# A change to a kernel

A Trainium2 kernel in Tile for eight cores. Each change is traced through the code before it is run; then its result is given, and at the end why.

## The inputs

From the reference program:

~~~python
D_MODEL = 1024
BATCH = 1
SEQ = 2048
DEPTH = 1
DEC_BATCH = 1
DEC_SEQ = 512
PAST_LEN = 128
MIX_WIDTH = D_MODEL
RET_WIDTH = MIX_WIDTH // 2
RET_HEADS = 4
RET_DK = RET_WIDTH // RET_HEADS
RET_DV = RET_WIDTH // RET_HEADS
RET_CHUNK = 128
MLA_HEADS = 8
MLA_D_NOPE = 64
MLA_D_ROPE = 32
MLA_D_V = (MIX_WIDTH - RET_WIDTH) // MLA_HEADS
MLA_Q_LORA = D_MODEL // 4
MLA_KV_LORA = D_MODEL // 8
MLA_BLOCK_Q = 128
N_EXPERTS = 16
EXPERT_FF = D_MODEL
EC_CAPACITY_FACTOR = 2
ROPE_BASE = 10000.0
LN_EPS = 1e-5
RMS_EPS = 1e-6
DN_ALPHA = (2.0 * DEPTH) ** 0.25
DN_BETA = (8.0 * DEPTH) ** -0.25
IN_COLS = 4 * RET_WIDTH + MLA_Q_LORA + MLA_KV_LORA + MLA_D_ROPE
kernel_name = "hymba_retnet_mla_ec_moe_encoder"
_drawn_inputs = setup_float32
def setup_float32(seed: int = 0) -> dict:
    key = jax.random.key(0)
    ks = jax.random.split(key, 24)
    f32 = jnp.float32
    nrm = lambda k, shape, scale: jax.random.normal(k, shape, f32) * scale
    decay_base = jnp.asarray(np.log(2.0 ** (5 + np.arange(RET_HEADS)) - 1.0), f32)
    return {
        "x_prompt": nrm(ks[0], (BATCH, SEQ, D_MODEL), 1.0),
        "x_sample": nrm(ks[1], (DEC_BATCH, DEC_SEQ, D_MODEL), 1.0),
        "w_in": nrm(ks[2], (DEPTH, D_MODEL, IN_COLS), D_MODEL ** -0.5),
        "ret_decay_fwd": decay_base[None] + nrm(ks[3], (DEPTH, RET_HEADS), 0.1),
        "ret_decay_bwd": decay_base[None] + nrm(ks[4], (DEPTH, RET_HEADS), 0.1),
        "ret_gn_w": 1.0 + nrm(ks[5], (DEPTH, RET_WIDTH), 0.01),
        "mla_q_norm_w": 1.0 + nrm(ks[6], (DEPTH, MLA_Q_LORA), 0.01),
        "mla_w_uq": nrm(ks[7], (DEPTH, MLA_Q_LORA, MLA_HEADS * (MLA_D_NOPE + MLA_D_ROPE)), MLA_Q_LORA ** -0.5),
        "mla_kv_norm_w": 1.0 + nrm(ks[8], (DEPTH, MLA_KV_LORA), 0.01),
        "mla_w_ukv": nrm(ks[9], (DEPTH, MLA_KV_LORA, MLA_HEADS * (MLA_D_NOPE + MLA_D_V)), MLA_KV_LORA ** -0.5),
        "mla_out_norm_w": 1.0 + nrm(ks[10], (DEPTH, MLA_HEADS * MLA_D_V), 0.01),
        "w_out": nrm(ks[11], (DEPTH, MIX_WIDTH, D_MODEL), MIX_WIDTH ** -0.5 * DN_BETA),
        "ln1_w": 1.0 + nrm(ks[12], (DEPTH, D_MODEL), 0.01),
        "ln1_b": nrm(ks[13], (DEPTH, D_MODEL), 0.01),
        "w_router": nrm(ks[14], (DEPTH, D_MODEL, N_EXPERTS), D_MODEL ** -0.5),
        "w_gate": nrm(ks[15], (DEPTH, N_EXPERTS, D_MODEL, EXPERT_FF), D_MODEL ** -0.5),
        "w_up": nrm(ks[16], (DEPTH, N_EXPERTS, D_MODEL, EXPERT_FF), D_MODEL ** -0.5),
        "w_down": nrm(ks[17], (DEPTH, N_EXPERTS, EXPERT_FF, D_MODEL), EXPERT_FF ** -0.5 * DN_BETA),
        "ln2_w": 1.0 + nrm(ks[18], (DEPTH, D_MODEL), 0.01),
        "ln2_b": nrm(ks[19], (DEPTH, D_MODEL), 0.01),
    }
def setup_float32(seed=0):
    import zlib
    import numpy as np
    out = dict(_drawn_inputs(seed))
    spreads = {}
    factors = {'ret_gn_w': 8.0,
     'mla_q_norm_w': 8.0,
     'mla_kv_norm_w': 7.296,
     'mla_out_norm_w': 8.0,
     'ln1_w': 4.835,
     'ln1_b': 5.082,
     'ln2_w': 5.783,
     'ln2_b': 5.681}
    for name, (base, spread) in spreads.items():
        noise = np.random.default_rng([zlib.crc32(name.encode()), seed]).standard_normal(out[name].shape)
        drawn = base * np.exp(spread * noise) if base else spread * noise
        out[name] = __import__('jax').numpy.asarray(drawn.astype(out[name].dtype))
    for name, factor in factors.items():
        out[name] = (out[name] * factor).astype(out[name].dtype)
    return out
def setup_inputs():
    return {k: jnp.asarray(v).astype(jnp.bfloat16) for k, v in setup_float32(0).items()}
~~~

## The kernel

This version passes the check below. Parts that the changes do not touch are left out, as marked.

~~~python
import math
import numpy as np
import concourse.bass as bass
from concourse import mybir
F32 = mybir.dt.float32
F16 = mybir.dt.float16
BF16 = mybir.dt.bfloat16
U32 = mybir.dt.uint32
ACTF = mybir.ActivationFunctionType
ALU = mybir.AluOpType
AX = mybir.AxisListType
GROUPS = [list(range(8))]
ALPHA = float(2.0 ** 0.25)
LN_EPS = 1e-5
RMS_EPS = 1e-6
ALL = ("core_a", "core_b", "hbm")
TN = (128, 128, 64)
TO = (0, 128, 256)
ROUNDS = 5
NF = (1, 2, 3, 3)
GAP = 10
def input_shard_spec():
    return {
        "x_prompt": (None, ALL, None),
        "x_sample": (None, ALL, None),
        "w_gate": (None, ALL, None, None),
        "w_up": (None, ALL, None, None),
        "w_down": (None, ALL, None, None),
    }
def _tables():
# ... lines 31 to 46 left out
    ropeQ = np.stack([np.tile(cq, (1, 8, 1)), np.tile(sq, (1, 8, 1))], axis=2).astype(np.float32)
    core = np.concatenate([ropeN.reshape(8, 128, -1), ropeK.reshape(8, 128, -1), ropeQ.reshape(8, 128, -1)], axis=2)
    j, R, i = np.meshgrid(np.arange(64), np.arange(8), np.arange(64), indexing="ij")
# ... lines 50 to 65 left out
    for c in range(24):
        vals[:, c, 0] = 2 * c if c < 16 else c - 16
        vals[:, c, 1] = np.arange(128)
    com = np.concatenate([np.maximum(dp, 0), np.maximum(-dp, 0), qi, kk.reshape(128, 4), vals.reshape(128, 48)], axis=1).astype(np.float32)
# ... lines 70 to 75 left out
def kernel(tc, ins, outs):
    nc = tc.nc
    V, S, P, T = nc.vector, nc.scalar, nc.gpsimd, nc.tensor
    core_np, com_np, h_np, ds_np = _tables()
    NCORE, NCOM = core_np.shape[2], com_np.shape[1]
# ... lines 81 to 83 left out
    h_d = nc.inline_tensor(h_np, name="tabh")
    pid = nc.sync.partition_id()
    xp_all = nc.dram_tensor("xp_all", [2048 * 1024], F16)
    xs_all = nc.dram_tensor("xs_all", [512 * 1024], F16)
    ym = [nc.dram_tensor(f"y_mine{c}", [2048 * 512], BF16) for c in range(2)]
    yms = nc.dram_tensor("y_mines", [512 * 1024], BF16)
    xp2 = xp_all[:].rearrange("(n d) -> n d", d=1024)
    xs2 = xs_all[:].rearrange("(n d) -> n d", d=1024)
    def bcast(*moves):
        with tc.collective(replica_groups=GROUPS, shared_outs=[m[0] for m in moves], sems=len(moves)) as cc:
            incs, trig = [], None
            for sem, (out, in_, kind, pattern) in zip(cc.sems, moves):
                n0 = len(tc.nc.cur_bb.bb.instructions)
                incs.append(cc.remote_dma_broadcast_einops(out, in_, remote_sem=sem, **{kind: pattern}))
                trig = [i for i in tc.nc.cur_bb.bb.instructions[n0:] if "Broadcast" in type(i).__name__][-1]
            for sem, inc, m in zip(cc.sems, incs, moves):
                cc.wait_inc(sem, inc, acquire=[m[0]])
        return trig
    def after(ins, mark):
        tc.add_manual_dep(ins, mark.name, mybir.DependencyInfo(mybir.DependencyClass.Sync, mybir.DependencyReason.DATA), reason="pacing")
    gp = tc.alloc_tile_pool(name="glob", bufs=1)
    psum = tc.alloc_tile_pool(name="psum", bufs=2, space=bass.MemoryType.PSUM)
    def pA():
        return psum.tile([128, 2, 512], F32, name="pA", tag="A", bufs=2)
    def pB(dt=F32):
        return psum.tile([128, 512 if dt == F32 else 1024], dt, name="pB", tag="B", bufs=2)
    def pO():
        return psum.tile([128, 512], F32, name="pO", tag="O", bufs=1)
    def pM(dt=F32):
        return psum.tile([128, 512 if dt == F32 else 1024], dt, name="pM", tag="M", bufs=1)
    vals = gp.tile([128, 24, 2], F32, name="vals")
    hh = gp.tile([128, 640], F16, name="hh")
    ident, utri, ones, iota = hh[:, 0:128], hh[:, 128:256], hh[:, 256:384], hh[:, 384:640]
    X = gp.tile([128, 3, 1024], BF16, name="X")
    lnw = gp.tile([128, 4, 1024], BF16, name="lnw")
    x1 = gp.tile([128, 3, 1024], F16, name="x1")
    wr = gp.tile([128, 8, 16], BF16, name="wr")
    identb = gp.tile([128, 128], BF16, name="identb")
    mp = tc.alloc_tile_pool(name="mix", bufs=1)
    pp = tc.alloc_tile_pool(name="proj", bufs=1, side="right")
    core = pp.tile([128, NCORE], F32, name="core")
    identf = pp.tile([128, 128], F32, name="identf")
    com = pp.tile([128, 1540], F32, name="com")
    dst_ = pp.tile([64, 1024], F32, name="dst")
    dec = mp.tile([128, 8], BF16, name="dec")
    ropeN = core[:, 0:384].rearrange("p (t c f) -> p t c f", t=3, c=2)
    ropeK = core[:, 384:576].rearrange("p (t c f) -> p t c f", t=3, c=2)
    ropeQ = core[:, 576:1216].rearrange("p (c f) -> p c f", c=2)
    f1, dsmp = dst_[:, 0:512], dst_[:, 512:1024]
    cexp = core[:, 1216:1232]
    cmask = core[:, 1232:1248]
    e1, dp = com[:, 0:512], com[:, 512:1024]
    qi = com[:, 1024:1536]
    kk = com[:, 1536:1540]
    def rrow(ap):
        return ap.partition_broadcast(128)
    nc.sync.dma_start(out=dec[:, 0:4], in_=rrow(ins["ret_decay_fwd"][0]))
    nc.sync.dma_start(out=dec[:, 4:8], in_=rrow(ins["ret_decay_bwd"][0]))
    nc.sync.dma_start(out=hh[:], in_=h_d[:, :])
    zt = gp.tile([128, 512], BF16, name="zt")
    V.memset(zt[:], 0.0)
    pw = pM()
    for _ in range(14):
        T.matmul(pw[:], lhsT=zt[:, 0:128], rhs=zt[:], start=True, stop=True)
    for t in range(2):
        nc.sync.dma_start(out=X[:, t, :], in_=ins["x_prompt"][0, 128 * t:128 * t + 128, :])
    nc.sync.dma_start(out=X[0:64, 2, :], in_=ins["x_sample"][0, :, :])
    win = pp.tile([128, 8, 2464], BF16, name="win")
    wv = ins["w_in"][0].rearrange("(k p) c -> p k c", p=128)
    nc.sync.dma_start(out=win[:, :, 2048:2464], in_=wv[:, :, 2048:2464])
    nc.sync.dma_start(out=core[:], in_=core_d[bass.ds(pid * 128, 128), :])
    nc.sync.dma_start(out=dst_[:], in_=ds_d[bass.ds(pid * 64, 64), :])
    wuq = pp.tile([128, 2, 768], BF16, name="wuq")
    nc.sync.dma_start(out=wuq[:], in_=ins["mla_w_uq"][0].rearrange("(k p) c -> p k c", p=128))
    wukv = pp.tile([128, 8, 128], BF16, name="wukv")
    nc.sync.dma_start(out=wukv[:], in_=ins["mla_w_ukv"][0].rearrange("p (h c) -> p h c", h=8))
    ncol = mp.tile([128, 8], BF16, name="ncol")
    nc.sync.dma_start(out=ncol[:, 0:2], in_=ins["mla_q_norm_w"][0].rearrange("(k p) -> p k", p=128), allow_slow_non_contiguous=True)
    nc.sync.dma_start(out=ncol[:, 2:3], in_=ins["mla_kv_norm_w"][0].rearrange("(k p) -> p k", p=128), allow_slow_non_contiguous=True)
    nc.sync.dma_start(out=ncol[:, 3:7], in_=ins["mla_out_norm_w"][0].rearrange("(k p) -> p k", p=128), allow_slow_non_contiguous=True)
    ncf = mp.tile([128, 8], F32, name="ncf")
    V.tensor_copy(ncf[:, 0:7], ncol[:, 0:7])
    for c in range(4):
        nc.sync.dma_start(out=win[:, :, 512 * c:512 * c + 512], in_=wv[:, :, 512 * c:512 * c + 512])
        if c == 1:
            nc.sync.dma_start(out=com[:], in_=com_d[:, 0:1540])
    nc.sync.dma_start(out=vals[:].rearrange("p c v -> p (c v)"), in_=com_d[:, 1540:1588])
    gnw = mp.tile([128, 512], BF16, name="gnw")
    nc.sync.dma_start(out=gnw[:], in_=rrow(ins["ret_gn_w"][0]))
    for i, n in enumerate(("ln1_w", "ln1_b", "ln2_w", "ln2_b")):
        nc.sync.dma_start(out=lnw[:, i, :], in_=rrow(ins[n][0]))
    nc.sync.dma_start(out=wr[:], in_=ins["w_router"][0].rearrange("(k p) e -> p k e", p=128))
    V.tensor_copy(identb[:], ident)
    V.tensor_copy(identf[:], ident)
    half = gp.tile([128, 8], F32, name="half")
    V.memset(half[:], -0.5)
    epsc = gp.tile([128, 2], F32, name="epsc")
    def rsqrt(out, in_, eps, tmp):
        n = in_.shape[0]
        P.tensor_scalar(tmp, in_, float(eps), None, op0=ALU.add)
        hv = half[0:n, 0:1]
        return P.tensor_tensor(out, tmp, hv.to_broadcast(list(in_.shape)) if list(in_.shape) != [n, 1] else hv, op=ALU.pow)
    xT = pp.tile([128, 8, 320], BF16, name="xT")
    for t in range(3):
        tn = TN[t]
        tp = pB(BF16)
        tpv = tp[:].rearrange("p (k n) -> p k n", k=8)
        for k in range(8):
            T.transpose(tpv[:, k, 0:tn], X[0:tn, t, 128 * k:128 * k + 128], identb[0:tn, 0:tn])
        V.tensor_copy(xT[:, :, TO[t]:TO[t] + tn], tpv[:, :, 0:tn])
    def proj(out, t, c0, c1):
        tn = TN[t]
        for k in range(8):
            T.matmul(out, lhsT=xT[:, k, TO[t]:TO[t] + tn], rhs=win[:, k, c0:c1], start=(k == 0), stop=(k == 7))
    qkn = pp.tile([128, 3, 2, 4, 2, 64], F16, name="qkn")
    gr = pp.tile([128, 3, 512], F16, name="gr")
    V.memset(gr[64:128, 2, :], 0.0)
    vn = mp.tile([128, 3, 512], F16, name="vn")
    g2 = mp.tile([128, 3, 512], F16, name="g2")
    qkT = mp.tile([128, 2, 4, 320], F16, name="qkT")
    qT, kT = qkT[:, 0], qkT[:, 1]
    sks = mp.tile([128, 768], F16, name="sks")
    P.memset(sks[:], 0.0)
    def ret_proj(t):
        tn, to = TN[t], TO[t]
        cosb = ropeN[0:tn, t, 0, :].unsqueeze(1).to_broadcast([tn, 8, 64])
        sinb = ropeN[0:tn, t, 1, :].unsqueeze(1).to_broadcast([tn, 8, 64])
# ... lines 211 to 216 left out
        ta = pp.tile([128, 8, 2, 64], F32, name="ta", bufs=1)
        tb = pp.tile([128, 8, 2, 64], F32, name="tb", bufs=1)
        for c in range(2):
            V.tensor_tensor(ta[0:tn, :, c, :], pqv[:, :, c, :], cosb, op=ALU.mult)
            V.tensor_tensor(tb[0:tn, :, c, :], pqv[:, :, 1 - c, :], sinb, op=ALU.mult)
        V.tensor_tensor(dst[:, :, 0, :], ta[0:tn, :, 0, :], tb[0:tn, :, 0, :], op=ALU.subtract)
        V.tensor_tensor(dst[:, :, 1, :], ta[0:tn, :, 1, :], tb[0:tn, :, 1, :], op=ALU.add)
        pv = pA()
        for c in range(2):
# ... lines 226 to 229 left out
    def ret_tr(t):
        tn, to = TN[t], TO[t]
        tp = pM(F16)
        for a in range(2):
            for h in range(4):
                g = 4 * a + h
                T.transpose(tp[:, 128 * g:128 * g + tn], qkn[0:tn, t, a, h].rearrange("p c f -> p (c f)"), ident[0:tn, 0:tn])
        S.copy(qkT[:, :, :, to:to + tn].rearrange("p a h n -> p (a h) n"), tp[:].rearrange("p (g n) -> p g n", g=8)[:, :, 0:tn])
        yield
    lgt = mp.tile([128, 8], F32, name="lgt")
    lg = mp.tile([128, 8], F32, name="lg")
    S.activation(lgt[:], dec[:], ACTF.Exp, scale=-1.0)
    S.activation(lgt[:], lgt[:], ACTF.Ln, bias=1.0)
    V.tensor_scalar(lg[:], lgt[:], -1.0, None, op0=ALU.mult)
    sqk = pp.tile([128, 8, 640], F16, name="sqk")
    sv = pp.tile([128, 8, 3, 65], F16, name="sv")
# ... lines 246 to 249 left out
    lat = pp.tile([128, 3, 384], F32, name="lat")
    krt = pp.tile([128, 3, 32], F32, name="krt")
    ms = pp.tile([128, 3, 2], F32, name="ms")
    mst = pp.tile([128, 3, 2], F32, name="mst")
    rs = pp.tile([128, 3, 2], F32, name="rs")
    junk = pp.tile([128, 512], F32, name="junk")
    V.memset(krt[:], 0.0)
    man = tc.manual_schedule(engines={mybir.EngineType.PE})
    man.__enter__()
    for t in range(3):
        tn = TN[t]
        pm = pB() if t == 2 else pA()[:, 0, :]
        proj(pm[0:tn, 0:416], t, 2048, 2464)
        S.activation(junk[0:tn, 0:256], pm[0:tn, 0:256], ACTF.Square, scale=1.0 / 16.0, accum_out=ms[0:tn, t, 0:1])
        last_sq = S.activation(junk[0:tn, 256:384], pm[0:tn, 256:384], ACTF.Square, scale=float(128 ** -0.5), accum_out=ms[0:tn, t, 1:2])
        last_pool = rsqrt(rs[0:tn, t, :], ms[0:tn, t, :], RMS_EPS, mst[0:tn, t, :])
        V.tensor_scalar(lat[0:tn, t, 0:256], pm[0:tn, 0:256], rs[0:tn, t, 0:1], None, op0=ALU.mult)
        V.tensor_scalar(lat[0:tn, t, 256:384], pm[0:tn, 256:384], rs[0:tn, t, 1:2], None, op0=ALU.mult)
        V.tensor_copy(krt[0:tn, t, :], pm[0:tn, 384:416])
    kra = pp.tile([128, 3, 32], F32, name="kra")
    krb = pp.tile([128, 3, 2, 16], F32, name="krb")
# ... lines 271 to 273 left out
    V.tensor_tensor(krb[:, :, 1, :], krv[:, :, 0, :], ropeK[:, :, 1, 16:32], op=ALU.mult)
    V.tensor_tensor(kra[:], kra[:], krb[:].rearrange("p t c f -> p t (c f)"), op=ALU.add)
    wuqv = wuq[:].rearrange("p k (h c) -> p k h c", h=8)
    wrot = pp.tile([128, 2, 8, 96 - 32], BF16, name="wrot")
    wnop = pp.tile([128, 2, 512], BF16, name="wnop")
    V.tensor_copy(wrot[:, :, :, 0:32], wuqv[:, :, :, 64:96])
    V.tensor_scalar(wrot[:, :, :, 32:48], wuqv[:, :, :, 80:96], -1.0, 0.0, op0=ALU.mult, op1=ALU.add)
    V.tensor_copy(wrot[:, :, :, 48:64], wuqv[:, :, :, 64:80])
    wrr = pp.tile([128, 2, 2, 256], BF16, name="wrr")
# ... lines 283 to 286 left out
    wkn = pp.tile([128, 2, 512], BF16, name="wkn")
    V.tensor_copy(wkn[:, 0, :].rearrange("p (h c) -> p h c", h=8), wukv[:, :, 0:64])
    V.tensor_copy(wkn[:, 1, :].rearrange("p (h c) -> p h c", h=8), wukv[:, :, 64:128])
    cqT = pp.tile([128, 2, 320], F16, name="cqT")
    ckT = pp.tile([128, 320], F16, name="ckT")
    krT = pp.tile([32, 320], F16, name="krT")
    LS = float(128 ** -0.5)
    lsb = mp.tile([128, 1], F32, name="lsb")
    V.memset(lsb[:], math.log(LS))
    Dm = mp.tile([128, 4, 512], F16, name="Dm")
    Ds = mp.tile([64, 4, 512], F16, name="Ds")
    qw = mp.tile([128, 2, 4, 256], F16, name="qw")
    kw = mp.tile([128, 2, 2, 4], F16, name="kw")
    co = mp.tile([128, 2, 4, 8], F32, name="co")
    cexpo = mp.tile([128, 2, 4, 8], F32, name="cexpo")
    kexpo = mp.tile([128, 2, 2, 4], F32, name="kexpo")
    def decay_small():
        lg3 = lg[:].rearrange("p (d h) -> p d h", d=2)
        V.tensor_tensor(cexpo[:], cexp.rearrange("p (d r) -> p d r", d=2).unsqueeze(2).to_broadcast([128, 2, 4, 8]), lg3.unsqueeze(3).to_broadcast([128, 2, 4, 8]), op=ALU.mult)
        V.tensor_tensor(kexpo[:], kk.rearrange("p (d t) -> p d t", d=2).unsqueeze(3).to_broadcast([128, 2, 2, 4]), lg3.unsqueeze(2).to_broadcast([128, 2, 2, 4]), op=ALU.mult)
        S.activation(co[:].rearrange("p d h r -> p (d h r)"), cexpo[:].rearrange("p d h r -> p (d h r)"), ACTF.Exp)
        S.activation(kw[:].rearrange("p d t h -> p (d t h)"), kexpo[:].rearrange("p d t h -> p (d t h)"), ACTF.Exp, bias=lsb[:])
        V.tensor_tensor(co[:], co[:], cmask.rearrange("p (d r) -> p d r", d=2).unsqueeze(2).to_broadcast([128, 2, 4, 8]), op=ALU.mult)
    def decay_sample(h):
        S.activation(Ds[:, h, :], f1[0:64, :], ACTF.Exp, bias=lsb[0:64, :], scale=lg[0:64, h:h + 1])
        eb = pp.tile([128, 512], F16, name="ea", bufs=2)
        S.activation(eb[0:64, :], dsmp[0:64, :], ACTF.Exp, scale=lg[0:64, 4 + h:5 + h])
        V.tensor_tensor(Ds[:, h, :], Ds[:, h, :], eb[0:64, :], op=ALU.mult)
    def decay_prompt(h):
        S.activation(Dm[:, h, :], e1[:], ACTF.Exp, bias=lsb[:], scale=lg[:, h:h + 1])
        ea = pp.tile([128, 512], F16, name="ea", bufs=2)
        S.activation(ea[:], dp, ACTF.Exp, scale=lg[:, 4 + h:5 + h])
        V.tensor_tensor(Dm[:, h, :], Dm[:, h, :], ea[:], op=ALU.mult)
        for d in range(2):
            S.activation(qw[:, d, h, :], qi[:, 256 * d:256 * d + 256], ACTF.Exp, scale=lg[:, 4 * d + h:4 * d + h + 1])
# ... lines 322 to 327 left out
        tn, to = TN[t], TO[t]
# ... lines 329 to 339 left out
    def head_pair(hp):
        pq, pk = pO(), pM()
        for k in range(2):
            T.matmul(pq[:, 0:320], lhsT=wnop[:, k, 128 * hp:128 * hp + 128], rhs=cqT[:, k, :], start=(k == 0), stop=(k == 1))
        T.matmul(pk[:, 0:320], lhsT=wkn[:, 0, 128 * hp:128 * hp + 128], rhs=ckT[:, :], start=True, stop=True)
        for i in range(2):
            S.activation(sqk[0:64, 2 * hp + i, 0:320], pq[64 * i:64 * i + 64, 0:320], ACTF.Copy, scale=sc4)
            if i and hp % 2:
                S.activation(sqk[0:64, 2 * hp + i, 320:640], pk[64 * i:64 * i + 64, 0:320], ACTF.Copy, scale=sc4)
            else:
                V.tensor_scalar(sqk[0:64, 2 * hp + i, 320:640], pk[64 * i:64 * i + 64, 0:320], sc4, None, op0=ALU.mult)
    def q_rope(g):
# ... lines 352 to 355 left out
        t1 = pp.tile([128, 320], F32, name="t1", bufs=2)
        t2 = pp.tile([128, 320], F32, name="t2", bufs=2)
        V.tensor_tensor(t1[:], pr[0][:, 0:320], ropeQ[:, 0, :], op=ALU.mult)
        V.tensor_tensor(t2[:], pr[1][:, 0:320], ropeQ[:, 1, :], op=ALU.mult)
        t3 = pp.tile([128, 320], F16, name="t3", bufs=2)
# ... lines 361 to 363 left out
    def v_heads(t):
        tn, to = TN[t], TO[t]
        pv = pB()
        T.matmul(pv[0:tn, :], lhsT=ckT[:, to:to + tn], rhs=wkn[:, 1, :], start=True, stop=True)
        acts.append(S.copy(sv[0:tn, :, t, 0:64], pv[0:tn, :].rearrange("p (h c) -> p h c", h=8)))
# ... lines 369 to 378 left out
    rqk = mp.tile([128, 8, 640], F16, name="rqk")
    rv = mp.tile([128, 8, 195], F16, name="rv")
    bcast((rqk[:], sqk[:], "rearrange", "R p S f -> S p R f"), (rv[:], sv[:].rearrange("p s t c -> p s (t c)"), "rearrange", "R p S f -> S p R f"))
    rvv = rv[:].rearrange("p r (t c) -> p r t c", t=3)
    sQ = mp.tile([128, 512], F16, name="sQ")
    sK = mp.tile([128, 512], F16, name="sK")
    P.tensor_copy(sQ[:].rearrange("p (r n) -> p r n", r=8), rqk[:, :, 256:320])
    V.tensor_copy(sK[:].rearrange("p (r n) -> p r n", r=8), rqk[:, :, 576:640])
    scr = nc.dram_tensor("scr", [128, 8], F16)
# ... lines 388 to 393 left out
    so = [mp.tile([TN[t], 8, 64], F16, name=f"so{t}") for t in range(3)]
    ro = [mp.tile([TN[t], 8, 64], F16, name=f"ro{t}") for t in range(3)]
    nm = mp.tile([128, 20], F16, name="nm")
    filler = []
    def fill(n=1):
        while n > 0 and filler:
            g = filler.pop(0)
            try:
                next(g)
                n -= 1
                filler.append(g)
            except StopIteration:
                pass
    def att_sample():
        mx = mp.tile([128, 4], F32, name="mxs")
# ... lines 409 to 421 left out
        def pvs(R, pt):
            for i in range(8):
                T.matmul(pov[:, i, 0:65], lhsT=pt[0:64, 64 * i:64 * i + 64], rhs=rvv[0:64, R, 2, :], start=(R == 0 and i % 4 == 0), stop=(R == 7), skip_group_check=True)
        prev = None
        for R in range(8):
            pb = pB()
            T.matmul(pb[0:64, :], lhsT=sK[:, 64 * R:64 * R + 64], rhs=sQ[:], start=True, stop=True)
            pt = mp.tile([128, 512], F16, name="pt", bufs=3)
# ... lines 430 to 436 left out
        rec = mp.tile([64, 8], F32, name="recs")
        V.reciprocal(rec[:], pov[:, :, 64])
        V.tensor_tensor(so[2][:], pov[:, :, 0:64], rec[:].unsqueeze(2).to_broadcast([64, 8, 64]), op=ALU.mult)
    def att_back(t):
        bcast((ro[t][:], so[t][:], "rearrange", "R p S f -> S p R f"))
    mxs = {}
    def passA(j, u):
        t, hf = j // 2, j % 2
        if u == 0:
            mxs[j] = mp.tile([128, 4, 2], F32, name="mx", bufs=2)
        i, c = u // 2, u % 2
        pa = pA()
        for w in range(2):
            a = 4 * c + 2 * w
            T.matmul(pa[:, w, :].rearrange("p (r n) -> p r n", r=2), lhsT=rqk[:, 4 * hf + i, 128 * t:128 * t + 128], rhs=rqk[:, a:a + 2, 320:576], start=True, stop=True)
        V.reduce_max(mxs[j][:, i, c:c + 1], pa[:].rearrange("p a b -> p (a b)"), axis=AX.X)
    def qview(j):
        t, hf = j // 2, j % 2
        return rqk[:, 4 * hf:4 * hf + 4, 128 * t:128 * t + 128]
    def maxrow(j):
        V.tensor_reduce(nm[:, 4 * j:4 * j + 4], mxs[j][:], axis=AX.X, op=ALU.max, negate=True)
        pr = pB()
        for i in range(4):
            T.matmul(pr[0:1, 128 * i:128 * i + 128], lhsT=nm[:, 4 * j + i:4 * j + i + 1], rhs=ident, start=True, stop=True)
        S.copy(qview(j)[96:97], pr[0:1, :].rearrange("p (r n) -> p r n", r=4))
    def passB(j, nxt, nfill):
# ... lines 463 to 466 left out
        def pvs(kt, pt):
            for i in range(4):
                T.matmul(pov[:, i, 0:65], lhsT=pt[:, 128 * i:128 * i + 128], rhs=rvv[:, kt // 2, kt % 2, :], start=(kt == 0 and i == 0), stop=(kt == 15), skip_group_check=True)
        prev = None
        for kt in range(16):
# ... lines 472 to 474 left out
            pt = mp.tile([128, 512], F16, name="pt", bufs=3)
# ... lines 476 to 486 left out
        rec = mp.tile([128, 4], F32, name="rec", bufs=2)
        V.reciprocal(rec[:], pov[:, :, 64])
        return V.tensor_tensor(so[t][:, 4 * hf:4 * hf + 4, :], pov[:, :, 0:64], rec[:].unsqueeze(2).to_broadcast([128, 4, 64]), op=ALU.mult)
    st = mp.tile([128, 8, 128], F16, name="st")
    mixT = [mp.tile([128, 8, TN[t]], F16, name=f"mixT{t}") for t in range(3)]
# ... lines 492 to 495 left out
    def run(g):
        for _ in g:
            pass
# ... lines 499 to 501 left out
    def load_w(pool, name, e):
        tl = pool.tile([128, 8, 1024], BF16, name=f"{name}{e}")
        src = ins[name][0, e].rearrange("(k p) f -> p k f", p=128)
        for q in range(4):
            def piece(mark, q=q):
                after(nc.sync.dma_start(out=tl[:, 2 * q:2 * q + 2, :], in_=src[:, 2 * q:2 * q + 2, :]).ins, mark)
            loads.append(piece)
        return tl
    def feed(mark, n=1):
        for _ in range(n):
            if loads:
                loads.pop(0)(mark)
    def retention():
# ... lines 515 to 534 left out
        kwt = pp.tile([128, 2, 2, 4, 128], F16, name="kwt")
# ... lines 536 to 545 left out
        rp = later["rp"] = tc.alloc_tile_pool(name="ret", bufs=1)
        wp = later["wp"] = tc.alloc_tile_pool(name="wts", bufs=1, side="right")
        rs = tc.alloc_tile_pool(name="rst", bufs=1, side="right")
        stA = rs.tile([128, 8, 1024], F16, name="stA")
        ksA = rs.tile([128, 8, 768], F16, name="ksA")
        sent = bcast((ksA[:], sks[:], "repeat", "R p f -> S p R f"), (stA[:], st[:].rearrange("p h n -> p (h n)"), "repeat", "R p f -> S p R f"))
        wout = later["wout"] = rp.tile([128, 8, 1024], BF16, name="wout")
# ... lines 553 to 557 left out
        def diag(g):
            dgs[g] = rs.tile([128, 8, 128], F16, name="dg", bufs=3)
            for r in range(0, 8, 2):
              with tc.issue_after(sent):
                P.tensor_tensor(dgs[g][:, r:r + 2], ident.unsqueeze(1).to_broadcast([128, 2, 128]), co[:, g // 4, g % 4, r:r + 2].unsqueeze(2).to_broadcast([128, 2, 128]), op=ALU.mult)
        Sm = rp.tile([128, 4, 512], F16, name="Sm")
        Ss = rp.tile([64, 4, 512], F16, name="Ss")
# ... lines 565 to 584 left out
        def ret_out(t):
# ... lines 586 to 599 left out
            bs = rp.tile([128, 4, 6], F32, name="bs", bufs=2)
            mv = rp.tile([128, 4, 2], F32, name="mv", bufs=2)
            rt = rp.tile([128, 4], F32, name="rt", bufs=2)
            rst = rp.tile([128, 4], F32, name="rst", bufs=2)
            on = rp.tile([128, 512], F16, name="on", bufs=2)
# ... lines 605 to 614 left out
        def ret_mix(t):
            tn = TN[t]
            on = outs_[0]
            tp = pB(F16)
            for k in range(4):
                T.transpose(tp[:, 128 * k:128 * k + tn], on[0:tn, 128 * k:128 * k + 128], ident[0:tn, 0:tn])
            S.copy(mixT[t][:, 0:4, :], tp[:, 0:512].rearrange("p (k n) -> p k n", k=4)[:, :, 0:tn])
            mixed.add(t)
            yield
        yield from ret_out(2)
        pv = rp.tile([128, 8, 128], F16, name="pv")
# ... lines 626 to 641 left out
        w2 = later["w2"] = tc.alloc_tile_pool(name="wts2", bufs=1, side="right")
# ... lines 643 to 653 left out
    def layernorm(y, n, out, wi, pool):
        st_ = pool.tile([128, 2, 6], F32, name="lst", bufs=2)
        mv_ = pool.tile([128, 2], F32, name="lmv", bufs=2)
        r1 = pool.tile([128, 1], F32, name="lr1", bufs=2)
        r2 = pool.tile([128, 1], F32, name="lr2", bufs=2)
        for c in range(2):
            V.bn_stats(st_[0:n, c, :], y[0:n, 512 * c:512 * c + 512])
        V.bn_aggr(mv_[0:n, :], st_[0:n].rearrange("p a b -> p (a b)"))
        rsqrt(r2[0:n], mv_[0:n, 1:2], LN_EPS, r1[0:n])
        for c in range(2):
            yc = y[0:n, 512 * c:512 * c + 512]
            V.scalar_tensor_tensor(yc, yc, mv_[0:n, 0:1], lnw[0:n, wi, 512 * c:512 * c + 512], op0=ALU.subtract, op1=ALU.mult)
        for c in range(2):
            yc = y[0:n, 512 * c:512 * c + 512]
            V.scalar_tensor_tensor(out[:, 512 * c:512 * c + 512], yc, r2[0:n], lnw[0:n, wi + 1, 512 * c:512 * c + 512], op0=ALU.mult, op1=ALU.add)
    af = gp.tile([128, 24, 2], F32, name="af")
    affw = {}
    affS = [gp.tile([128, 8, 2], F32, name=f"affS{t}") for t in range(3)]
    V.memset(affS[2][:], -1.0)
    def mix_out(t):
        while t not in mixed or (t == 0 and not later.get("att0")):
            yield
        rp, wout = later["rp"], later["wout"]
        tn, to = TN[t], TO[t]
        ms2 = rp.tile([128, 1], F32, name="ms2", bufs=2)
        mt2 = rp.tile([128, 1], F32, name="mt2", bufs=2)
        rs2 = rp.tile([128, 1], F32, name="rs2", bufs=2)
        an = rp.tile([128, 8, 64], F16, name="an", bufs=2)
        S.activation(an[0:tn], ro[t][:], ACTF.Square, scale=float(512 ** -0.5), accum_out=ms2[0:tn])
        rsqrt(rs2[0:tn], ms2[0:tn], RMS_EPS, mt2[0:tn])
        V.tensor_scalar(an[0:tn], ro[t][:], rs2[0:tn], None, op0=ALU.mult)
        y = rp.tile([128, 1024], F32, name="y", bufs=2)
        yield
        yield
        tp = pM(F16)
        for k in range(4):
            T.transpose(tp[:, 128 * k:128 * k + tn], an[0:tn, 2 * k:2 * k + 2, :].rearrange("p h c -> p (h c)"), ident[0:tn, 0:tn])
        for k in range(4):
            S.activation(mixT[t][:, 4 + k, :], tp[:, 128 * k:128 * k + tn], ACTF.Copy, scale=ncf[:, 3 + k:4 + k])
        yield
        pm = pA()
        for c in range(2):
            for k in range(8):
                T.matmul(pm[0:tn, c, :], lhsT=mixT[t][:, k, :], rhs=wout[:, k, 512 * c:512 * c + 512], start=(k == 0), stop=(k == 7))
            V.scalar_tensor_tensor(y[0:tn, 512 * c:512 * c + 512], X[0:tn, t, 512 * c:512 * c + 512], ALPHA, pm[0:tn, c, :], op0=ALU.mult, op1=ALU.add)
            yield
        layernorm(y, tn, x1[0:tn, t, :], 0, rp)
        for _ in range(4):
            yield
        tp = pM(F16)
        for k in range(8):
            T.transpose(tp[:, 128 * k:128 * k + tn], x1[0:tn, t, 128 * k:128 * k + 128], ident[0:tn, 0:tn])
        x1T = rp.tile([128, 8, 128], F16, name="x1T", bufs=1)
        S.copy(x1T[:, :, 0:tn], tp[:].rearrange("p (k n) -> p k n", k=8)[:, :, 0:tn])
        yield
        pl = pM()
        for k in range(8):
            T.matmul(pl[0:tn, 0:16], lhsT=x1T[:, k, 0:tn], rhs=wr[:, k, :], start=(k == 0), stop=(k == 7))
        lm = rp.tile([128, 1], F32, name="lm", bufs=2)
        le = rp.tile([128, 16], F32, name="le", bufs=2)
        ls = rp.tile([128, 1], F32, name="ls", bufs=2)
        lr = rp.tile([128, 1], F32, name="lr", bufs=2)
        V.tensor_reduce(lm[0:tn], pl[0:tn, 0:16], axis=AX.X, op=ALU.max, negate=True)
        S.activation(le[0:tn], pl[0:tn, 0:16], ACTF.Exp, bias=lm[0:tn], accum_out=ls[0:tn])
        V.reciprocal(lr[0:tn], ls[0:tn])
        affw[t] = V.tensor_scalar(affS[t][0:tn], le[0:tn].rearrange("p (s e) -> p s e", e=2), lr[0:tn], None, op0=ALU.mult).ins
        bcast((af[:, 8 * t:8 * t + 8, :], affS[t][:], "rearrange", "R p S f -> S p R f"))
        if t < 2:
            bcast((xp2[1024 * t:1024 * t + 1024, :], x1[:, t, :], "repeat", "R p f -> S (R p) f"))
        else:
            bcast((xs2[:, :], x1[0:64, t, :], "repeat", "R p f -> S (R p) f"))
        yield
    filler.append(retention())
    if True:
        fill(4)
        att_sample()
# ... lines 730 to 735 left out
        for j in range(4):
            sow = passB(j, j + 1 if j < 3 else None, NF[j])
            if j == 1:
                att_back(0)
                later["att0"] = True
                filler.append(mix_out(0))
            if j < 3:
# ... lines 743 to 749 left out
    rp, wp, w2 = later["rp"], later["wp"], later["w2"]
    rp.release()
    mp.release()
    ep = tc.alloc_tile_pool(name="moe", bufs=1)
    feed(affw[1], 1000)
    wgu[1][1] = load_w(ep, "w_up", 1)
    feed(affw[1], 1000)
    tk = tc.alloc_tile_pool(name="topk", bufs=1)
    itf = ep.tile([128, 32], F32, name="itf")
    V.tensor_scalar(itf[:], iota[:, 0:32], 1.0, None, op0=ALU.add)
    onf = ep.tile([128, 16], F32, name="onf")
    V.memset(onf[:], 1.0)
    def topk(c0, n, cap):
        u = f"k{c0}"
        a_ = af[:, c0:c0 + n, :]
        lo = tk.tile([128, 2], F32, name="lo" + u)
        V.memset(lo[:], 0.0)
        vt = tk.tile([128, n, 2, 4], F16, name="vt" + u)
        for e in range(2):
            P.tensor_copy(vt[:, :, e, 0:2], vals[:, c0:c0 + n, :])
        P.tensor_copy(vt[:, :, :, 2], a_)
        P.tensor_tensor(vt[:, :, :, 3], a_, vt[:, :, :, 2], op=ALU.subtract)
        step = 1.0
        for rd in range(ROUNDS):
            step = step / 32.0
            thr = tk.tile([128, 2, 32], F32, name="thr" + u)
            cmp = tk.tile([128, n, 2, 32], F16, name="cmp" + u)
            ge = tk.tile([128, 2, 32], F32, name="ge" + u)
            nn = tk.tile([128, 2], F32, name="nn" + u)
            V.scalar_tensor_tensor(thr[:], itf[:].unsqueeze(1).to_broadcast([128, 2, 32]), float(step), lo[:].unsqueeze(2).to_broadcast([128, 2, 32]), op0=ALU.mult, op1=ALU.add)
            V.tensor_tensor(cmp[:], a_.unsqueeze(3).to_broadcast([128, n, 2, 32]), thr[:].unsqueeze(1).to_broadcast([128, n, 2, 32]), op=ALU.is_ge)
            pc = pM()
            for c in range(n):
                T.matmul(pc[:, 0:64], lhsT=ones, rhs=cmp[:, c].rearrange("p e j -> p (e j)"), start=(c == 0), stop=(c == n - 1))
            V.tensor_scalar(ge[:].rearrange("p a b -> p (a b)"), pc[:, 0:64], float(cap), None, op0=ALU.is_ge)
            V.reduce_sum(nn[:], ge[:], axis=AX.X)
            V.scalar_tensor_tensor(lo[:], nn[:], float(step), lo[:], op0=ALU.mult, op1=ALU.add)
        mk = tk.tile([128, 2, n], F16, name="mk" + u)
        V.tensor_tensor(mk[:], a_.rearrange("p c e -> p e c"), lo[:].unsqueeze(2).to_broadcast([128, 2, n]), op=ALU.is_ge)
        mkf = mk[:].rearrange("p a c -> p (a c)")
        pc = pM()
        T.matmul(pc[:, 0:2 * n], lhsT=ones, rhs=mkf, start=True, stop=True)
        T.matmul(pc[:, 64:64 + 2 * n], lhsT=utri, rhs=mkf, start=True, stop=True)
        pos = tk.tile([128, 2 * n], F32, name="pos" + u)
        tot = tk.tile([128, 2 * n], F32, name="tot" + u)
        inc_ = tk.tile([128, 2, n], F32, name="inc" + u)
        V.tensor_scalar(pos[:], mkf, -4096.0, 4096.0, op0=ALU.mult, op1=ALU.add)
        V.tensor_copy(tot[:], pc[:, 0:2 * n])
        V.tensor_tensor(pos[:], pos[:], pc[:, 64:64 + 2 * n], op=ALU.add)
        V.tensor_tensor(pos[:], pos[:], tot[:], op=ALU.subtract)
        for a in range(2):
            V.tensor_tensor_scan(inc_[:, a, :], onf[:, 0:n], tot[:, n * a:n * a + n], 0.0, op0=ALU.mult, op1=ALU.add)
        V.tensor_tensor(pos[:], pos[:], inc_[:].rearrange("p a c -> p (a c)"), op=ALU.add)
        pi = pM()
        nh = max(cap // 128, 1)
        if cap == 64:
            for c in range(n):
                oh = tk.tile([128, 128], F16, name="oh" + u, bufs=2)
                for e in range(2):
                    V.tensor_scalar(oh[:, 64 * e:64 * e + 64], iota[:, 0:64], pos[:, n * e + c:n * e + c + 1], None, op0=ALU.is_equal)
                    T.matmul(pi[64 * e:64 * e + 64, 0:4], lhsT=oh[:, 64 * e:64 * e + 64], rhs=vt[:, c, e, :], start=(c == 0), stop=(c == n - 1), skip_group_check=True)
            m = 1
        else:
            first = True
            for e in range(2):
                for c in range(n):
                    eng = P if c % 4 == 3 else V
                    oh = tk.tile([128, 256], F16, name="oh" + u, bufs=4)
                    eng.tensor_scalar(oh[:], iota, pos[:, n * e + c:n * e + c + 1], None, op0=ALU.is_equal)
                    for hf in range(2):
                        T.matmul(pi[:, 8 * (2 * e + hf):8 * (2 * e + hf) + 4], lhsT=oh[:, 128 * hf:128 * hf + 128], rhs=vt[:, c, e, :], start=first, stop=(c == n - 1), skip_group_check=True)
                        first = False
            m = 4
        iv = ep.tile([128, m, 4], F32, name="iv" + u)
        V.tensor_copy(iv[:], pi[:, 0:8 * m].rearrange("p (a b) -> p a b", b=8)[:, :, 0:4])
        idf = ep.tile([128, m], F32, name="idf" + u)
        idx = ep.tile([128, m], U32, name="idx" + u)
        gate = ep.tile([128, m], F32, name="gate" + u)
        V.scalar_tensor_tensor(idf[:], iv[:, :, 0], 64.0, iv[:, :, 1], op0=ALU.mult, op1=ALU.add)
        V.tensor_copy(idx[:], idf[:])
        P.tensor_tensor(gate[:], iv[:, :, 2], iv[:, :, 3], op=ALU.add)
        return idx, gate
    def gather(idx, a, src, dst):
        xe = tk.tile([128, 1024], F16, name="xe", bufs=3)
        P.indirect_dma_start(out=xe[:], out_offset=None, in_=src, in_offset=bass.IndirectOffsetOnAxis(ap=idx[:, a:a + 1], axis=0))
        tp = pB(F16)
        tpv = tp[:].rearrange("p (k n) -> p k n", k=8)
        for k in range(8):
            T.transpose(tpv[:, k, :], xe[:, 128 * k:128 * k + 128], ident)
        V.tensor_copy(dst, tpv)
    idS, gtS = topk(16, 8, 64)
    xeS = ep.tile([128, 8, 128], F16, name="xeS")
    gather(idS, 0, xs2[:, :], xeS[:])
    idP, gtP = topk(0, 16, 256)
    xeT = ep.tile([128, 8, 2, 256], F16, name="xeT")
    for a in range(4):
        gather(idP, a, xp2[:, :], xeT[:, :, a // 2, 128 * (a % 2):128 * (a % 2) + 128])
    tk.release()
    F = {}
    def finish(t, pms, pool):
        tn, to = TN[t], TO[t]
        y = ep.tile([128, 1024], F32, name="y2", bufs=2)
        for c in range(2):
            V.scalar_tensor_tensor(y[0:tn, 512 * c:512 * c + 512], x1[0:tn, t, 512 * c:512 * c + 512], ALPHA, pms[c][0:tn, :], op0=ALU.mult, op1=ALU.add)
        ob = ep.tile([128, 1024], BF16, name="ob", bufs=2)
        layernorm(y, tn, ob[0:tn, :], 2, ep)
        F[t] = pool.tile([128, 8, 1024], BF16, name=f"F{t}")
        bcast((F[t][0:tn], ob[0:tn, :], "repeat", "R p f -> S p R f"))
        if t < 2:
            nc.sync.dma_start(out=outs[0][0].rearrange("(r n) d -> n r d", r=8)[128 * t:128 * t + 128], in_=F[t][:])
        else:
            nc.sync.dma_start(out=outs[1][0].rearrange("(r n) d -> n r d", r=8), in_=F[t][0:64])
    sp = tc.alloc_tile_pool(name="smp", bufs=1)
    hS = sp.tile([128, 2, 8, 64], BF16, name="hS")
    ixs = sp.tile([64, 2], U32, name="ixs")
    for e in range(2):
        V.tensor_copy(ixs[:, e:e + 1], idS[64 * e:64 * e + 64, 0:1])
    for e in range(2):
        pg = pA()
        for w in range(2):
            for f in range(8):
                for k in range(8):
                    T.matmul(pg[:, w, 64 * f:64 * f + 64], lhsT=wgu[e][w][:, k, 128 * f:128 * f + 128], rhs=xeS[:, k, 64 * e:64 * e + 64], start=(k == 0 and f == 0), stop=(k == 7), skip_group_check=True)
        sg = sp.tile([128, 512], F32, name="sgs", bufs=2)
        S.activation(sg[:], pg[:, 0, :], ACTF.Silu)
        V.tensor_tensor(hS[:, e].rearrange("p f n -> p (f n)"), sg[:], pg[:, 1, :], op=ALU.mult)
    ys2 = yms[:].rearrange("(n d) -> n d", d=1024)
    for e in range(2):
        ysm = sp.tile([64, 1024], BF16, name="ysm", bufs=2)
        q0 = 64 * e
        for c in range(2):
            py = pB()
            for k in range(8):
                T.matmul(py[q0:q0 + 64, :], lhsT=hS[:, e, k, :], rhs=wd[e][:, k, 512 * c:512 * c + 512], start=(k == 0), stop=(k == 7))
            V.tensor_scalar(ysm[:, 512 * c:512 * c + 512], py[q0:q0 + 64, :], gtS[q0:q0 + 64, 0:1], None, op0=ALU.mult)
        P.indirect_dma_start(out=ys2, out_offset=bass.IndirectOffsetOnAxis(ap=ixs[:, e:e + 1], axis=0), in_=ysm[:], in_offset=None, compute_op=ALU.add if e else ALU.bypass)
    yrS = sp.tile([64, 8, 1024], BF16, name="yrS")
    bcast((yrS[:], ys2, "rearrange", "R (S p) f -> S p R f"))
    pms = [pO(), pM()]
    for c in range(2):
        for R in range(8):
            T.matmul(pms[c][0:64, :], lhsT=identb[0:64, 0:64], rhs=yrS[:, R, 512 * c:512 * c + 512], start=(R == 0), stop=(R == 7))
    finish(2, pms, sp)
    sp.release()
    hT = [ep.tile([128, 8, 256], BF16, name=f"hT{e}") for e in range(2)]
    for e in range(2):
        for f in range(8):
            pg = pA()
            for w in range(2):
                for k in range(8):
                    T.matmul(pg[:, w, 0:256], lhsT=wgu[e][w][:, k, 128 * f:128 * f + 128], rhs=xeT[:, k, e, :], start=(k == 0), stop=(k == 7))
            sg = ep.tile([128, 256], F32, name="sgl", bufs=2)
            S.activation(sg[:], pg[:, 0, 0:256], ACTF.Silu)
            V.tensor_tensor(hT[e][:, f, :], sg[:], pg[:, 1, 0:256], op=ALU.mult)
    w2.release()
    fp = tc.alloc_tile_pool(name="fin", bufs=1, side="right")
    yr = {}
    pms = {}
    for c in range(2):
        y2 = ym[c][:].rearrange("(n d) -> n d", d=512)
        for e in range(2):
            for a in range(2):
                py = pB()
                for k in range(8):
                    T.matmul(py[:], lhsT=hT[e][:, k, 128 * a:128 * a + 128], rhs=wd[e][:, k, 512 * c:512 * c + 512], start=(k == 0), stop=(k == 7))
                ys = ep.tile([128, 512], BF16, name="ys", bufs=4)
                col = 2 * e + a
                V.tensor_scalar(ys[:], py[:], gtP[:, col:col + 1], None, op0=ALU.mult)
                P.indirect_dma_start(out=y2, out_offset=bass.IndirectOffsetOnAxis(ap=idP[:, col:col + 1], axis=0), in_=ys[:], in_offset=None, compute_op=ALU.add if e else ALU.bypass)
        for t in range(2):
            yr[c, t] = fp.tile([128, 8, 512], BF16, name=f"yr{c}{t}")
            bcast((yr[c, t][:], y2[1024 * t:1024 * t + 1024, :], "rearrange", "R (S p) f -> S p R f"))
    for c in range(2):
        for t in range(2):
            if c == 0:
                pms[t] = pA()
            for R in range(8):
                T.matmul(pms[t][:, c, :], lhsT=identb[:], rhs=yr[c, t][:, R, :], start=(R == 0), stop=(R == 7))
    for t in range(2):
        finish(t, [pms[t][:, 0, :], pms[t][:, 1, :]], fp)
    ep.release()
    fp.release()
    wp.release()
    psum.release()
    gp.release()
~~~

## The check

Each version is built for the chip and then run in the instruction-level simulator with its race detector on. The run must end, and the outputs must be finite and agree with the reference within bounds. A version can fail by a data race, a semaphore race, a deadlock, NaN or inf, wrong values, a read of memory that it has not written, or a refusal by the build. The simulator fills memory that was never written with NaN and refuses most reads of bytes that still belong to an earlier tile. Tile gives a tile its slot at its first write; tiles of one tag take their slots in the order in which the code first writes them, while other ready work may be reordered; a deadlock over slots is found when the kernel is built.

## Change 1, to the kernel above

~~~diff
--- before.py
+++ after.py
@@ -2,6 +2,7 @@
 import numpy as np
 import concourse.bass as bass
 from concourse import mybir
+from concourse.libnrt import PhysicalAddress, get_dma_mask_from_physical, logical_to_physical_core_id
 F32 = mybir.dt.float32
 F16 = mybir.dt.float16
 BF16 = mybir.dt.bfloat16
@@ -99,6 +100,21 @@
             for sem, inc, m in zip(cc.sems, incs, moves):
                 cc.wait_inc(sem, inc, acquire=[m[0]])
         return trig
+    def to_root(out, pieces):
+        with tc.collective(replica_groups=GROUPS, shared_outs=[out], sems=1 + len(pieces)) as cc:
+            passed = cc.sems[0]
+            inc = cc.remote_sem_update_broadcast(passed).ins.remote_sem_inc()
+            for arm in tc.SwitchCoreId([mybir.EngineType.Pool]):
+                me = arm.logical % 8
+                chip = [logical_to_physical_core_id(arm.logical - me + r, arm.node_id_4, trn_type="TRN2") for r in range(8)]
+                pa = PhysicalAddress.from_phys(chip[0], node_id=arm.node_id_4)
+                masks = [get_dma_mask_from_physical(c, chip[0]) for c in chip]
+                for sem, (slots, in_) in zip(cc.sems[1:], pieces):
+                    cc.remote_dma(slots[:, me], in_, remote_sem=sem, pid=pa.pnc, routing_id=pa.rid, dma_engine_mask=masks[me])
+                if me == 0:
+                    for sem, (slots, in_) in zip(cc.sems[1:], pieces):
+                        cc.wait_inc(sem, sum(m.bit_count() for m in masks), acquire=[slots])
+            cc.wait_inc(passed, inc, acquire=[out])
     def after(ins, mark):
         tc.add_manual_dep(ins, mark.name, mybir.DependencyInfo(mybir.DependencyClass.Sync, mybir.DependencyReason.DATA), reason="pacing")
     gp = tc.alloc_tile_pool(name="glob", bufs=1)
@@ -114,12 +130,12 @@
     vals = gp.tile([128, 24, 2], F32, name="vals")
     hh = gp.tile([128, 640], F16, name="hh")
     ident, utri, ones, iota = hh[:, 0:128], hh[:, 128:256], hh[:, 256:384], hh[:, 384:640]
-    X = gp.tile([128, 3, 1024], BF16, name="X")
     lnw = gp.tile([128, 4, 1024], BF16, name="lnw")
     x1 = gp.tile([128, 3, 1024], F16, name="x1")
     wr = gp.tile([128, 8, 16], BF16, name="wr")
     identb = gp.tile([128, 128], BF16, name="identb")
     mp = tc.alloc_tile_pool(name="mix", bufs=1)
+    X = mp.tile([128, 3, 1024], BF16, name="X")
     pp = tc.alloc_tile_pool(name="proj", bufs=1, side="right")
     core = pp.tile([128, NCORE], F32, name="core")
     identf = pp.tile([128, 128], F32, name="identf")
@@ -846,20 +862,36 @@
         gather(idP, a, xp2[:, :], xeT[:, :, a // 2, 128 * (a % 2):128 * (a % 2) + 128])
     tk.release()
     F = {}
-    def finish(t, pms, pool):
-        tn, to = TN[t], TO[t]
+    xa = [ep.tile([128, 1024], F16, name=f"xa{t}") for t in range(3)]
+    obs = [ep.tile([128, 1024], BF16, name=f"ob{t}") for t in range(3)]
+    fst = [ep.tile([128, 2, 6], F32, name=f"fst{t}") for t in range(3)]
+    with tc.issue_after(affw[1]):
+        for t in range(3):
+            S.activation(xa[t][0:TN[t]], x1[0:TN[t], t, :], ACTF.Copy, scale=ALPHA)
+    def gathered(t, c, pm, yr):
+        tn = TN[t]
+        cs = slice(512 * c, 512 * c + 512)
+        T.matmul(pm, lhsT=ident[0:tn, 0:tn], rhs=xa[t][0:tn, cs], start=True, stop=False)
+        for R in range(8):
+            T.matmul(pm, lhsT=identb[0:tn, 0:tn], rhs=yr(R), start=False, stop=(R == 7))
+        V.bn_stats(fst[t][0:tn, c, :], pm)
+    def finish(t, pms):
+        n = TN[t]
+        mv_ = ep.tile([128, 2], F32, name="fmv", bufs=2)
+        r1 = ep.tile([128, 1], F32, name="fr1", bufs=2)
+        r2 = ep.tile([128, 1], F32, name="fr2", bufs=2)
         y = ep.tile([128, 1024], F32, name="y2", bufs=2)
-        for c in range(2):
-            V.scalar_tensor_tensor(y[0:tn, 512 * c:512 * c + 512], x1[0:tn, t, 512 * c:512 * c + 512], ALPHA, pms[c][0:tn, :], op0=ALU.mult, op1=ALU.add)
-        ob = ep.tile([128, 1024], BF16, name="ob", bufs=2)
-        layernorm(y, tn, ob[0:tn, :], 2, ep)
-        F[t] = pool.tile([128, 8, 1024], BF16, name=f"F{t}")
-        bcast((F[t][0:tn], ob[0:tn, :], "repeat", "R p f -> S p R f"))
-        if t < 2:
-            nc.sync.dma_start(out=outs[0][0].rearrange("(r n) d -> n r d", r=8)[128 * t:128 * t + 128], in_=F[t][:])
-        else:
-            nc.sync.dma_start(out=outs[1][0].rearrange("(r n) d -> n r d", r=8), in_=F[t][0:64])
+        V.bn_aggr(mv_[0:n, :], fst[t][0:n].rearrange("p a b -> p (a b)"))
+        rsqrt(r2[0:n], mv_[0:n, 1:2], LN_EPS, r1[0:n])
+        for c in range(2):
+            V.scalar_tensor_tensor(y[0:n, 512 * c:512 * c + 512], pms[c], mv_[0:n, 0:1], lnw[0:n, 2, 512 * c:512 * c + 512], op0=ALU.subtract, op1=ALU.mult)
+        for c in range(2):
+            cs = slice(512 * c, 512 * c + 512)
+            V.scalar_tensor_tensor(obs[t][0:n, cs], y[0:n, cs], r2[0:n], lnw[0:n, 3, cs], op0=ALU.mult, op1=ALU.add)
     sp = tc.alloc_tile_pool(name="smp", bufs=1)
+    F = sp.tile([128, 2, 8, 1024], BF16, name="F")
+    yrS, FS = F[0:64, 0], F[0:64, 1]
+    P.memset(F[64:128], 0.0)
     hS = sp.tile([128, 2, 8, 64], BF16, name="hS")
     ixs = sp.tile([64, 2], U32, name="ixs")
     for e in range(2):
@@ -883,14 +915,13 @@
                 T.matmul(py[q0:q0 + 64, :], lhsT=hS[:, e, k, :], rhs=wd[e][:, k, 512 * c:512 * c + 512], start=(k == 0), stop=(k == 7))
             V.tensor_scalar(ysm[:, 512 * c:512 * c + 512], py[q0:q0 + 64, :], gtS[q0:q0 + 64, 0:1], None, op0=ALU.mult)
         P.indirect_dma_start(out=ys2, out_offset=bass.IndirectOffsetOnAxis(ap=ixs[:, e:e + 1], axis=0), in_=ysm[:], in_offset=None, compute_op=ALU.add if e else ALU.bypass)
-    yrS = sp.tile([64, 8, 1024], BF16, name="yrS")
-    bcast((yrS[:], ys2, "rearrange", "R (S p) f -> S p R f"))
-    pms = [pO(), pM()]
+    bcast((yrS, ys2, "rearrange", "R (S p) f -> S p R f"))
+    pms = [pO()[0:64, :], pM()[0:64, :]]
     for c in range(2):
-        for R in range(8):
-            T.matmul(pms[c][0:64, :], lhsT=identb[0:64, 0:64], rhs=yrS[:, R, 512 * c:512 * c + 512], start=(R == 0), stop=(R == 7))
-    finish(2, pms, sp)
-    sp.release()
+        gathered(2, c, pms[c], lambda R: yrS[:, R, 512 * c:512 * c + 512])
+    finish(2, pms)
+    bcast((FS, obs[2][0:64, :], "repeat", "R p f -> S p R f"))
+    nc.sync.dma_start(out=outs[1][0].rearrange("(r n) d -> n r d", r=8), in_=FS)
     hT = [ep.tile([128, 8, 256], BF16, name=f"hT{e}") for e in range(2)]
     for e in range(2):
         for f in range(8):
@@ -918,15 +949,20 @@
                 P.indirect_dma_start(out=y2, out_offset=bass.IndirectOffsetOnAxis(ap=idP[:, col:col + 1], axis=0), in_=ys[:], in_offset=None, compute_op=ALU.add if e else ALU.bypass)
         for t in range(2):
             yr[c, t] = fp.tile([128, 8, 512], BF16, name=f"yr{c}{t}")
-            bcast((yr[c, t][:], y2[1024 * t:1024 * t + 1024, :], "rearrange", "R (S p) f -> S p R f"))
+        bcast(*[(yr[c, t][:], y2[1024 * t:1024 * t + 1024, :], "rearrange", "R (S p) f -> S p R f") for t in range(2)])
     for c in range(2):
         for t in range(2):
             if c == 0:
                 pms[t] = pA()
-            for R in range(8):
-                T.matmul(pms[t][:, c, :], lhsT=identb[:], rhs=yr[c, t][:, R, :], start=(R == 0), stop=(R == 7))
+            gathered(t, c, pms[t][:, c, :], lambda R: yr[c, t][:, R, :])
     for t in range(2):
-        finish(t, [pms[t][:, 0, :], pms[t][:, 1, :]], fp)
+        finish(t, [pms[t][:, 0, :], pms[t][:, 1, :]])
+    halves = [(t, 64 * h) for t in range(2) for h in range(2)]
+    to_root(F[:], [(F[q:q + 64, t], obs[t][q:q + 64, :]) for t, q in halves])
+    ov = outs[0][0].rearrange("(r n) d -> n r d", r=8)
+    for t, q in halves:
+        nc.sync.dma_start(out=ov[128 * t + q:128 * t + q + 64], in_=F[q:q + 64, t])
+    sp.release()
     ep.release()
     fp.release()
     wp.release()
~~~

### Trace

1. Hunks in order.
 - An import of `PhysicalAddress`, `get_dma_mask_from_physical` and `logical_to_physical_core_id`.
 - A new helper `to_root`: one semaphore `passed` plus one per piece, and a Pool switch over core ids.
 - `X` moves from `gp` to `mp`.
 - `finish` is split. `xa`, `obs` and `fst` are new in `ep`; `gathered` puts ALPHA·x1 through the PE and takes `bn_stats` from PSUM. `F` becomes one `[128, 2, 8, 1024]` BF16 tile in `sp`, with `yrS` and `FS` as its lower-partition halves and a Pool memset above.
 - The sample tail uses those views, and `sp` stays open.
 - The prompt tail merges two broadcasts per `c`. It replaces the two output broadcasts by `to_root`, followed by four output DMAs.

2. `X` in `mp`. Its writers are the sync DMAs at the start. Its readers are the `xT` transposes and `mix_out`'s `X[0:tn, t, ...]`. Both are traced before `mp.release()`, since the fed loads wait on `affw[1]` from `mix_out(1)`. No later printed line names `X`. The move costs nothing in correctness.

3. Space, in bytes per partition at the sample phase.
 - `gp`: 192+1280+8192+6144+256+256+1024+32+8+192+192 = 17768.
 - `ep`: `w_up1` 16384, `xeS` 2048, `xeT` 8192, `xa` 6144, `obs` 6144, `y2` 8192, `hT` 8192, `sgl` 2048, `ys` 4096, and about 510 of small tiles, giving about 61950.
 - `sp`: `F` 32768, `hS` 2048, `sgs` 4096, `ysm` 4096, `ixs` 8, giving 43016.
 - The left side is about 122730. Six expert weights are in use, one of them in `ep`, so the right side holds five at 16384 = 81920.
 - The total is about 204650 against about 208 KiB usable (224 KiB less 16 KiB), so some 8 KiB is left. Part of `wts` and `wts2` is in omitted lines. Before the change `sp` was also 43016 (`yrS` 16384 and `F2` 16384 in place of `F`), so net growth is about 2 KiB.
 - At the end, `fin` has shrunk from 65536 to 32768 while `sp` keeps 43016. The growth of about 10 KiB comes after `w2.release()`.
 Space is not the likely failure.

4. `xa[t]`: `S.activation(xa[t][0:TN[t]], x1[0:TN[t], t, :], ACTF.Copy, scale=ALPHA)`. Rows read for t=2 are 0..63, which `layernorm` wrote into `x1[0:tn, t, :]`. The block's marker `affw[1]` is a Vector instruction and these run on Scalar, so `issue_after` adds no edge. Data dependencies on `x1` still order them. FP16 rounding of 1.19·x1 is relative 2^-11, below the BF16 output's rounding.

5. `gathered` for t=2, c=0. `pm` is `pO()[0:64, :]`, one bank. The first matmul is `start=True, stop=False` with lhsT `ident[0:64, 0:64]` and rhs `xa[2][0:64, 0:512]`, both FP16. Eight BF16 matmuls with `start=False` follow, the last with `stop`. Does anything clear the bits in between? c=1 uses `pM()`, another bank. For the prompt, `pms[t][:, c, :]` are the four banks of the two `A` slots, each with one start and one group at a time. Per the Trainium skill's PSUM page, `first_mm` clears only its own bank and quadrants, so all nine terms accumulate. Accumulation is in FP32.

6. The lambdas name `c` and `t` late, but `gathered` calls `yr(R)` within the same trip. For c=1, t=0 it reads `yr[1,0][:, R, :]`, which is right.

7. Does `bn_stats` from PSUM collide with the PE? It depends on the `stop` matmul in its own bank. The next group goes to another bank: (c0,t0), (c0,t1), (c1,t0), (c1,t1) are four different banks. In `finish`, `scalar_tensor_tensor` has one PSUM tensor input, with `lnw` and `mv_` in SBUF. That stays within the skill's limit of one PSUM tensor input for VectorE. `pA` has two slots and both stay held to the end, with no third request.

8. Statistics: `fst[t][0:n, c, :]` is filled for c=0 and 1 before `bn_aggr`. The formula is ((z−mean)·w)·rstd + b, as `layernorm` had it, with indices 2 and 3. `fmv`, `fr1` and `fr2` have two buffers; the third use follows the first's readers in code order, so no slot cycle arises.

9. `F` on every core. `yrS = F[0:64, 0]` is written by the first sample broadcast and `FS = F[0:64, 1]` by the second. `P.memset(F[64:128], 0.0)` covers the rest. Every byte that the last four DMAs read is thus written even on a core that receives no prompt data, so no NaN fill is met there.

10. `to_root` shapes. The pieces are (0,0), (0,64), (1,0), (1,64). `F[q:q+64, t]` is [64, 8, 1024] and `slots[:, me]` is [64, 1024]. The source `obs[t][q:q+64, :]` is [64, 1024], so source and destination partitions match. me=0, 3 and 7 land in slots 0, 3 and 7 of core 0, disjoint. The output view `n (r) d` places slot r at rows 256r+128t+q, the same order as before.

11. May a sender overwrite core 0's `yrS` while its PE still reads it? `shared_outs=[F[:]]` covers the whole tile, so the collective's readiness depends on its earlier accessors. Those include the `gathered(2, ...)` matmuls, the memset and the sync DMA from `FS`. This is the mechanism that every `bcast` uses for its peers, applied here to a larger region. The Trainium skill does not say how `tc.collective` orders this.

12. Waits. `sems=5`: one `passed`, four for pieces. Each piece's wait on core 0 is the sum of all eight masks' bit counts. Partial sums cannot satisfy it, and each piece has its own semaphore, so there is no confusion between pieces. Whether a remote DMA posts one increment per mask bit is the builder's matter; the skill's count of one per participating engine agrees with it. Cores 1..7 neither wait on these semaphores nor receive increments on them.

13. Does the output DMA on core 0 wait for the arrivals? The arm is for Pool. `cc.wait_inc(passed, inc, acquire=[out])` comes after the switch, and Pool's sequencer takes its waits in order, so passing `passed` means the four waits were passed. The sync DMAs read `F`, which that last wait acquires. The order holds. All eight cores issue the `passed` update before any of these `wait_inc`s, so no wait cycle appears among them.

14. Values on cores 1..7: their `outs[0]` holds old `yrS`, `FS` or zeros. Only core 0 has the full prompt output. If the check compares every core's copy, that is wrong values. The printed text has no output placement. The memset gives those cores something defined to write, which fits an output read from core 0.

15. The merged broadcast has two moves and two semaphores, the form already used for `rqk` and `rv`. Both moves read `y2` after the four scatters. Release order is `sp`, `ep` on the left and `fp`, `wp` on the right, each a stack.

16. Weighing: no certain fault was found. The riskiest new access is the remote write into core 0's `F` over `yrS` and `FS`, closed by `shared_outs=[out]` and the final `acquire=[out]`. The main remaining doubt is the prompt output on cores 1..7, then the builder's handling of waits inside the switch arm. The forecast is a pass.

Verdict before the run: it passes the check (chance of passing: 69 in 100).

### Result

The version passed the check.

## Why change 1 passed

A near version read memory that it had not written, or went out of bounds:

~~~text
concourse.bass_interp.WorkerFailure: Worker process crashed during simulation: 1 (exit code 1), 2 (exit code 1), 3 (exit code 1), 4 (exit code 1), 5 (exit code 1), 6 (exit code 1), 7 (exit code 1), 8 (exit code 1)
Worker 1 raised RuntimeError: Attempt to read data for sbuf tensor x1_105 (id: 9) accessed memory that's partially uninitialized
(The other workers' errors are in this exception's `raised`, and on stderr.)
~~~

From that version to this one:

~~~diff
--- before.py
+++ after.py
@@ -868,5 +868,5 @@
     with tc.issue_after(affw[1]):
         for t in range(3):
-            S.activation(xa[t][:], x1[:, t, :], ACTF.Copy, scale=ALPHA)
+            S.activation(xa[t][0:TN[t]], x1[0:TN[t], t, :], ACTF.Copy, scale=ALPHA)
     def gathered(t, c, pm, yr):
         tn = TN[t]
~~~

`x1` is `[128, 3, 1024]`, but its third block holds only 64 tokens. The only printed writer of that block is `layernorm(y, tn, x1[0:tn, t, :], 0, rp)`, with `TN[2]` = 64. Rows 64 to 127 of `x1[:, 2, :]` are never written.

The new copy keeps to the written rows: `S.activation(xa[t][0:TN[t]], x1[0:TN[t], t, :], ACTF.Copy, scale=ALPHA)`. Its consumer keeps to them as well: `rhs=xa[t][0:tn, cs]`.

The near version differs only there: it read `x1[:, t, :]`. At t=2 that takes in the 64 unwritten rows, and the message names the tensor: `x1_105` "accessed memory that's partially uninitialized". It does not name the instruction. The pair is near certain, since this line is the whole difference. The near version would not have used those rows of `xa[2]`; the read itself is refused.

The deciding rule comes from the check and the message: every element that such an activation reads must have been written, whether or not its result is used.

The same care shows in `P.memset(F[64:128], 0.0)`. With the sample views over `F[0:64]`, it leaves no part of `F` unwritten on a core that receives no prompt pieces, and the last four DMAs read all of `F`.

On a chip. No chip run of this version is shown, and a pass in the simulator leaves that open.

The trace in hindsight. The forecast was right. Step 4 decided it: "Rows read for t=2 are 0..63", matched to the write by `layernorm`.

Step 13 is false: "passing `passed` means the four waits were passed". `cc.wait_inc` executes nothing on Pool here. The output DMAs wait because they read buffers named in `acquire=[slots]`.

Step 12 is false: "Cores 1..7 neither wait on these semaphores". After the join a dependent waits for the largest total over the arms, and the join pads the other cores up to it.

The run settles the doubts about core outputs and the switch arm for this check. Step 3 leaned on left-out weight pools; step 11 guessed at the collective's ordering.

To carry over. When a copy of a tile with a short last block is added, compare the rows it reads with the rows its writer filled, even if the extra rows are never used afterwards.
